# A change to a kernel

A Trainium2 kernel in Tile. Each change is traced through the code before it is run; then its result is given, and at the end why.

## The inputs

From the reference program:

~~~python
D_MODEL = 1024
BATCH = 1
SEQ = 256
DEPTH = 2
CHUNK = 64
D_MIX = D_MODEL
POOL_WINDOWS = (2, 4, 8, 16)
N_POOL_GROUPS = len(POOL_WINDOWS)
D_POOL = D_MIX // 4
POOL_GC = D_POOL // N_POOL_GROUPS
D_SGU = D_MIX // 2
SGU_HEADS = 4
SGU_HD = D_SGU // SGU_HEADS
SGU_BLOCK = 128
D_CONV = D_MIX - D_POOL - D_SGU
CONV_W = 3
D_IN = D_POOL + 2 * D_SGU + 3 * D_CONV
SPLITS = (D_POOL, D_POOL + D_SGU, D_POOL + 2 * D_SGU, D_POOL + 2 * D_SGU + D_CONV, D_POOL + 2 * D_SGU + 2 * D_CONV)
D_FF = (7 * D_MODEL) // 2
N_EXPERTS = 8
TOP_K = 2
N_DENSE = (DEPTH + 1) // 2
N_MOE = DEPTH // 2
EPS = 1e-6
kernel_name = "hybrid_pool_sgu_shortconv_moe"
_drawn_inputs = setup_inputs
def setup_inputs(seed: int = 0) -> dict:
    key = jax.random.key(seed)
    ks = jax.random.split(key, 24)
    def nrm(k, shape, scale):
        return jax.random.normal(k, shape, jnp.float32) * scale
    return {
        "x": nrm(ks[0], (BATCH, SEQ, D_MODEL), 1.0),
        "norm1_g": 1.0 + nrm(ks[1], (DEPTH, D_MODEL), 0.05),
        "w_in": nrm(ks[2], (DEPTH, D_MODEL, D_IN), D_MODEL ** -0.5),
        "pool_w": nrm(ks[3], (DEPTH, N_POOL_GROUPS, POOL_GC, POOL_GC), POOL_GC ** -0.5),
        "pool_scale": 1.0 + nrm(ks[4], (DEPTH, D_POOL), 0.1),
        "sgu_ln_g": 1.0 + nrm(ks[5], (DEPTH, D_SGU), 0.05),
        "sgu_ln_b": nrm(ks[6], (DEPTH, D_SGU), 0.02),
        "sgu_w": nrm(ks[7], (DEPTH, SGU_HEADS, SGU_BLOCK, SGU_BLOCK), SGU_BLOCK ** -0.5),
        "sgu_b": 1.0 + nrm(ks[8], (DEPTH, SGU_HEADS, SGU_BLOCK), 0.05),
        "conv_w": nrm(ks[9], (DEPTH, CONV_W, D_CONV), CONV_W ** -0.5),
        "group_g": 1.0 + nrm(ks[10], (DEPTH, D_MIX), 0.05),
        "w_out": nrm(ks[11], (DEPTH, D_MIX, D_MODEL), D_MIX ** -0.5),
        "norm2_g": 1.0 + nrm(ks[12], (DEPTH, D_MODEL), 0.05),
        "ffn_w_gate": nrm(ks[13], (N_DENSE, D_MODEL, D_FF), D_MODEL ** -0.5),
        "ffn_w_up": nrm(ks[14], (N_DENSE, D_MODEL, D_FF), D_MODEL ** -0.5),
        "ffn_w_down": nrm(ks[15], (N_DENSE, D_FF, D_MODEL), D_FF ** -0.5),
        "router_w": nrm(ks[16], (N_MOE, D_MODEL, N_EXPERTS), D_MODEL ** -0.5),
        "router_b": nrm(ks[17], (N_MOE, N_EXPERTS), 0.01),
        "moe_w_gate": nrm(ks[18], (N_MOE, N_EXPERTS, D_MODEL, D_FF), D_MODEL ** -0.5),
        "moe_w_up": nrm(ks[19], (N_MOE, N_EXPERTS, D_MODEL, D_FF), D_MODEL ** -0.5),
        "moe_w_down": nrm(ks[20], (N_MOE, N_EXPERTS, D_FF, D_MODEL), D_FF ** -0.5),
        "final_g": 1.0 + nrm(ks[21], (D_MODEL,), 0.05),
    }
def setup_inputs(seed=0):
    import zlib
    import numpy as np
    out = dict(_drawn_inputs(seed))
    spreads = {}
    factors = {'sgu_ln_b': 3.386, 'router_b': 4.577}
    for name, (base, spread) in spreads.items():
        noise = np.random.default_rng([zlib.crc32(name.encode()), seed]).standard_normal(out[name].shape)
        drawn = base * np.exp(spread * noise) if base else spread * noise
        out[name] = __import__('jax').numpy.asarray(drawn.astype(out[name].dtype))
    for name, factor in factors.items():
        out[name] = (out[name] * factor).astype(out[name].dtype)
    return out
~~~

## The kernel

This version passes the check below. Parts that the changes do not touch are left out, as marked.

~~~python
from contextlib import ExitStack
import concourse.bass as bass
import concourse.tile as tile
from concourse import mybir
from concourse._compat import with_exitstack
F32 = mybir.dt.float32
F32R = mybir.dt.float32r
BF16 = mybir.dt.bfloat16
I32 = mybir.dt.int32
AF = mybir.ActivationFunctionType
ALU = mybir.AluOpType
AX = mybir.AxisListType
PSUM = bass.MemoryType.PSUM
P = 128
D = 1024
T = 256
NB = T // P
KD = D // P
FF = 3584
NPAN = FF // 512
NE = 8
EPS = 1e-6
PAD = 16
OFF = 1000.0
NEG = -3.0e38
C_PS, C_CW, C_GA, C_GC, C_SB, C_RW = 0, 4, 16, 20, 24, 32
# ... lines 27 to 39 stand in the diff
    mxs = ExitStack()
    mx = mxs.enter_context(tc.tile_pool(name="mx", bufs=1))
    ps = ctx.enter_context(tc.tile_pool(name="ps", bufs=4, space=PSUM))
    def bank(tag, name):
        return ps.tile([P, 512], F32, tag=tag, name=name)
    order = []
    def add_mixer(l):
        order.extend(w_in[l * 8 + i] for i in range(8))
# ... lines 48 to 62 stand in the diff
        for kind, e, n in steps:
            src = {"G": g, "U": u, "D": d}[kind]
            order.extend(src[(e * NPAN + n) * 2 + i] for i in range(2))
    dense_steps, moe_steps = panel_steps(1), panel_steps(NE)
    add_mixer(0)
    add_ffn(dense_steps, w_gate, w_up, w_down)
    add_mixer(1)
    moe0 = 2 * len(order)
    add_ffn(moe_steps, m_gate, m_up, m_down)
# ... lines 72 to 91 stand in the diff
    def w_conv(j, eng=None):
        while pos[1] < min(j, 2 * NW):
# ... lines 94 to 114 stand in the diff
            w_conv(i + NWC)
        h, lo = conv.pop(i)
        return (h.rearrange("p (k n) -> p k n", k=k), lo.rearrange("p (k n) -> p k n", k=k))
    def group(k, n):
        first = pos[2]
        w_conv(first + NWC)
        return [piece(k, True) for _ in range(n)]
    def release(chain, n=NWC):
        with ExitStack() as st:
            for ins in chain:
                st.enter_context(tc.issue_after(ins.ins))
            w_conv(min(pos[2] + NWC, pos[1] + n))
    def mm3(o, xh, xl, wh, wl, start, stop):
        nc.tensor.matmul(o, xh, wh, start=start, stop=False)
        nc.tensor.matmul(o, xl, wh, start=False, stop=False)
        nc.tensor.matmul(o, xh, wl, start=False, stop=stop)
    xs = cst.tile([P, NB, D], F32, name="xs")
    con = cst.tile([P, N_CON], F32, name="con")
    par = cst.tile([P, C_WS], F32, name="par")
    rcnt = mx.tile([P, 2, T], F32, name="rcnt")
    wsT = mx.tile([P, 2, 4, P], F32, name="wsT")
    nc.sync.dma_start(xs[:, 0, :512], x[:P, :512])
    nc.scalar.dma_start(con[:, :P], consts[:, :P])
    nc.scalar.dma_start(par, params[:, :C_WS])
    w_dma(1, lambda: nc.sync.dma_start(xs[:, 0, 512:], x[:P, 512:]))
    nc.sync.dma_start(xs[:, 1], x[P:])
    w_dma(2)
    w_dma(4)
    nc.sync.dma_start(wsT, params[:, C_WS:].rearrange("p (l h i) -> p l h i", l=2, h=4))
    nc.sync.dma_start(con[:, P:], consts[:, P:K_RC])
    nc.sync.dma_start(rcnt, consts[:, K_RC:].rearrange("p (c t) -> p c t", c=2))
    def load_rows(l, eng):
        lnr = mx.tile([P, D], F32, tag="lnr", name=f"lnr{l}")
        eng.dma_start(lnr, rows[l].partition_broadcast(P))
        gbr = mx.tile([P, 512], F32, tag="gbr", name=f"gbr{l}")
        eng.dma_start(gbr, rows_s[l].partition_broadcast(P))
        return lnr, gbr
# ... lines 152 to 157 stand in the diff
    mhalf = cst.tile([P, 2], F32, name="mhalf")
    nc.vector.memset(mhalf, -0.5)
    nc.scalar.copy(mhalf[:, 1:2], mhalf[:, 0:1])
    ones_b = cst.tile([P, P], BF16, name="ones_b")
    nc.vector.memset(ones_b, 1.0)
    tri_b = cst.tile([P, P], BF16, name="tri_b")
    rwg = cst.tile([P, KD, NE], F32, name="rwg")
    def load_rest():
        nc.vector.tensor_copy(tri_b, con[:, K_TRI:K_TRI + P])
        nc.gpsimd.memset(wsT[64:, :, :, :64], 0.0)
        nc.vector.tensor_tensor(scg, par[:, C_PS:C_PS + 4], par[:, C_GA:C_GA + 4], op=ALU.mult)
        nc.vector.tensor_tensor(rwg, par[:, C_RW:C_RW + 64].rearrange("p (k e) -> p k e", k=KD),
                                par[:, C_N2 + 8:C_N2 + 16].unsqueeze(2).to_broadcast([P, KD, NE]), op=ALU.mult)
# ... lines 171 to 176 left out
    rb_t = cst.tile([P, NE], F32, name="rb_t")
    nc.gpsimd.dma_start(rb_t, rb.partition_broadcast(P))
    scg = cst.tile([P, 4], F32, name="scg")
    apad = mx.tile([P, 2, PAD + T], F32, name="apad")
    nc.gpsimd.memset(apad[:, :, :PAD], 0.0)
    s_t = mx.tile([P, 2, PAD + T], F32, name="s_t")
    nc.gpsimd.memset(s_t[:, :, :PAD], 0.0)
    t_t = mx.tile([P, 2, PAD + T], F32, name="t_t")
    nc.gpsimd.memset(t_t[:, :, :PAD], 0.0)
# ... lines 186 to 192 stand in the diff
        return (r, i) if ins else r
    last_junk = []
    def stats(b, nm, ins=False):
        junk = t2(f"junk{nm}{b}", BF16)
        last_junk[:] = [junk]
        ss = [col(f"ss{nm}{b}{i}") for i in range(2)]
        for i in range(2):
            q = slice(i * 512, (i + 1) * 512)
            nc.scalar.activation(junk, xs[:, b, q], AF.Square, scale=1.0 / 32.0, accum_out=ss[i])
        tot = col(f"tot{nm}{b}")
        nc.vector.scalar_tensor_tensor(tot, ss[0], EPS, ss[1], op0=ALU.add, op1=ALU.add)
        if ins:
            return (tot, *rstd_of(tot, f"rs{nm}{b}", True))
        return tot, rstd_of(tot, f"rs{nm}{b}")
    def transpose4(src, i, nm, tag="mm"):
        pt = bank(tag, f"tr{nm}")
        for c in range(4):
            nc.tensor.transpose(pt[:, c * P:(c + 1) * P], src[:, (i * 4 + c) * P:(i * 4 + c + 1) * P], ident)
        return pt
    def split(hi, lo, pt):
        return (nc.scalar.copy(hi, pt),
                nc.vector.tensor_tensor(lo, pt, hi.bitcast(F32), op=ALU.subtract))
    def big(name, dt=F32R):
        return sb.tile([P, KD, T], dt, tag="big", name=name, bufs=4)
# ... lines 217 to 228 left out
    def token_products(acc, hT, lT, groups, between=None):
        k0 = 0
        for gi, n in enumerate(groups):
            ws = group(2, n) if n > 1 else [piece(2)]
            for b in range(NB):
                tk = slice(b * P, (b + 1) * P)
                for j in range(2 * n):
                    kk = k0 + j
                    wh, wl = ws[j // 2]
# ... lines 238 to 241 left out
    def channel_products(acc, hT, lT):
        for c in range(2):
            wh, wl = piece(8)
# ... lines 245 to 260 left out
    def mixer(l, hT, lT, tots, rss, after):
        def token_panel(nm, tag):
            acc = [bank(tag, f"{nm}{l}{b}") for b in range(NB)]
            token_products(acc, hT, lT, (3, 1) if nm == "v" else (1, 1, 1, 1))
            return acc
        def channel_panel(nm, tag="mm"):
# ... lines 267 to 272 left out
        pv = token_panel("v", "dn")
# ... lines 274 to 289 left out
        pu = token_panel("u", "mm")
        us = []
# ... lines 292 to 346 left out
        for b in range(NB):
            pt = transpose4(ybs[b], 0, f"yb{l}{b}", "dn").rearrange("p (c t) -> p c t", c=4)
# ... lines 349 to 352 left out
        py = bank("dn", f"py{l}").rearrange("p (c t) -> p c t", c=2)
# ... lines 354 to 383 left out
        def project(acc, b, k, w, first, last):
            wh, wl = w
            tk = slice(b * P, (b + 1) * P)
            for n in range(2):
                q = slice(n * 512, (n + 1) * 512)
                mm3(acc[b][n], yT[:, k, tk], yTl[:, k, tk], wh[:, 0, q], wl[:, 0, q], first, last)
        def project_out(acc, b, r):
            for n in range(2):
                q = slice(n * 512, (n + 1) * 512)
                nc.vector.scalar_tensor_tensor(xs[:, b, q], acc[b][n], r[b], xs[:, b, q], op0=ALU.mult, op1=ALU.add)
        def accs(tag, nm):
            return [[bank(tag, f"o{nm}{l}{b}{n}") for n in range(2)] for b in range(NB)]
        ab = accs("dn", "b")
# ... lines 397 to 403 left out
        rc_s = group_rstd(sqc, "c")
        aa = accs("mm", "a")
        w = piece(1)
        for b in range(NB):
            project(aa, b, 0, w, True, False)
# ... lines 409 to 415 stand in the diff
            project(aa, b, 1, ws[0], False, True)
            with tc.high_priority():
                project_out(aa, b, ra_s)
            project(ac, b, 6, ws[1], True, False)
            project(ac, b, 7, ws[2], False, True)
# ... lines 421 to 425 left out
            elif b == 0:
                release(ch, 1)
    def dense_ffn(hT, lT, rss, after):
        gact, hTs, acc = {}, {}, {}
# ... lines 430 to 432 left out
        for kind, e, n in dense_steps:
            last = n == NPAN - 1
            if kind == "G" and n == 0:
                pp = [bank("mm", f"G0{b}") for b in range(NB)]
                token_products(pp, hT, lT, (3, 1))
                gs = []
                for b in range(NB):
                    gt = t2(f"sg0{b}")
# ... lines 441 to 443 left out
            elif kind == "G":
                for i in range(2):
                    pp = channel_products(bank("mm", f"G{n}{i}"), hT, lT)
                    gt = t2(f"sg{n}{i}")
# ... lines 448 to 450 left out
            elif kind == "U":
                for i in range(2):
                    pp = channel_products(bank("mm", f"U{n}{i}"), hT, lT)
                    if n == 0:
                        pt = bank("mm", f"gT{i}")
# ... lines 456 to 459 left out
                        gt = t2(f"sgT{i}")
                        nc.vector.tensor_tensor(v(gt), v(pt), rB, op=ALU.mult)
                    else:
                        gt = gact.pop((n, i))
                        nc.gpsimd.tensor_tensor(v(gt), v(gt), rB, op=ALU.mult)
                    nc.vector.tensor_tensor(gt, gt, pp, op=ALU.mult)
                    hh, hl = t2(f"hh{n}{i}", F32R), t2(f"hl{n}{i}", F32R)
                    split(hh, hl, gt)
                    hTs[n, i] = (v(hh), v(hl))
            else:
                if n == 0:
                    for b in range(NB):
                        for i in range(2):
                            acc[b, i] = bank("dn", f"dn{b}{i}")
                k0 = 0
                for g in (1, 3) if last else (1, 1, 1, 1):
                    ws = group(1, g) if g > 1 else [piece(1)]
                    for b in range(NB):
                        tk = slice(b * P, (b + 1) * P)
                        for j, (wh, wl) in enumerate(ws):
                            hh, hl = hTs[n, (k0 + j) // 2]
                            c = (k0 + j) % 2
                            for i in range(2):
                                q = slice(i * 512, (i + 1) * 512)
                                mm3(acc[b, i], hh[:, c, tk], hl[:, c, tk], wh[:, 0, q], wl[:, 0, q],
                                    n == 0 and k0 + j == 0, last and k0 + j == 3)
                        if last and k0 > 0:
                            with tc.high_priority():
                                for i in range(2):
                                    q = slice(i * 512, (i + 1) * 512)
# ... lines 490 to 497 stand in the diff
    selb = cst.tile([P, NB, NE], BF16, name="selb")
    rsx = cst.tile([P, NB, 2], F32R, name="rsx")
    last_pow = []
    def route_block(b, xh, xl):
        pts = [transpose4(xs[:, b], i, f"r{b}{i}") for i in range(2)]
        xT = []
        for i in range(2):
            t = t2(f"rT{b}{i}")
            if i == 0:
                nc.scalar.copy(t, pts[i])
            else:
                nc.vector.tensor_copy(t, pts[i])
            xT.append(t.rearrange("p (c t) -> p c t", c=4))
        _, rs, pw = stats(b, "r", True)
        plt = bank("mm", f"plt{b}")
        for k in range(KD):
            nc.tensor.matmul(plt[:NE, :P], rwg[:, k], xT[k // 4][:, k % 4], start=k == 0, stop=k == KD - 1)
        lt = sb.tile([NE, P], F32, tag="lt", name=f"lt{b}")
        nc.vector.tensor_copy(lt, plt[:NE, :P])
        plb = bank("mm", f"plb{b}")
        nc.tensor.transpose(plb[:, :NE], lt, ident[:NE, :NE])
        nc.vector.scalar_tensor_tensor(lg[:, b], plb[:, :NE], rs, rb_t, op0=ALU.mult, op1=ALU.add)
        li = lg[:, b].unsqueeze(1).to_broadcast([P, NE, NE])
        lj = lg[:, b].unsqueeze(2).to_broadcast([P, NE, NE])
        gt = sb.tile([P, NE, NE], F32, tag="r64", name=f"r_gt{b}", bufs=2)
        eq = sb.tile([P, NE, NE], F32, tag="r64", name=f"r_eq{b}", bufs=2)
        nc.vector.tensor_tensor(gt, li, lj, op=ALU.is_gt)
        nc.vector.tensor_tensor(eq, li, lj, op=ALU.is_equal)
        nc.vector.tensor_tensor(eq, eq, tri8, op=ALU.mult)
        nc.vector.tensor_tensor(gt, gt, eq, op=ALU.add)
        nc.vector.tensor_reduce(rank[:, b].unsqueeze(2), gt, axis=AX.X, op=ALU.add)
        v = nc.vector.tensor_scalar(selb[:, b], rank[:, b], 1.5, None, op0=ALU.is_lt)
        last_pow[:] = [pw]
        a = nc.scalar.copy(xh[:, b], xs[:, b])
        with tc.issue_after(pw.ins):
            nc.gpsimd.tensor_tensor(xl[:, b], xs[:, b], xh[:, b].bitcast(F32), op=ALU.subtract)
        nc.vector.tensor_copy(rsx[:, b, 0:1], rs)
        nc.vector.tensor_tensor(rsx[:, b, 1:2], rs, rsx[:, b, 0:1].bitcast(F32), op=ALU.subtract)
        return a, v
    def keep_warm(n):
        pw = bank("dn", "warm")
        for _ in range(n):
            nc.tensor.matmul(pw, ones_b, last_junk[0], start=True, stop=True)
    def route_slots():
        pr = bank("mm", "prank")
        nc.tensor.matmul(pr[:, 0:8], tri_b, selb[:, 0], start=True, stop=True)
        nc.tensor.matmul(pr[:, 8:16], ones_b, selb[:, 0], start=True, stop=False)
# ... lines 545 to 552 stand in the diff
            return cst.tile([P, NB, NE], F32, name=name)
        def s1(name):
            return cst.tile([P, NB, 1], F32, name=name)
        tmp, hot = s8("r_tmp"), [s8("r_o0"), s8("r_o1")]
        mx = [s1("r_m0"), s1("r_m1")]
        for r in range(2):
            nc.vector.tensor_scalar(hot[r], rank, float(r), None, op0=ALU.is_equal)
            nc.vector.tensor_tensor(tmp, hot[r], lg, op=ALU.mult)
            nc.vector.tensor_reduce(mx[r], tmp, axis=AX.X, op=ALU.add)
        ex, den, p1, p2 = s1("r_ex"), s1("r_den"), s1("r_p1"), s1("r_p2")
        nc.vector.tensor_tensor(ex, mx[1], mx[0], op=ALU.subtract)
        nc.scalar.activation(ex, ex, AF.Exp)
# ... lines 565 to 596 stand in the diff
            for b in range(NB):
                r = S[:, b].rearrange("p j t -> p (j t)")
# ... lines 599 to 718 stand in the diff
        for b in range(NB):
            t = t2(f"xf{nm}{b}")
            nc.gpsimd.tensor_tensor(t, xs[:, b, q[0]], fin_row[0], op=ALU.mult)
            xg.append(t)
        junk = [t2(f"fj{nm}{i}", BF16) for i in range(2)]
        ss = [[col(f"fs{nm}{b}{i}") for i in range(2)] for b in range(NB)]
        for i in range(2):
            for b in range(NB):
                nc.scalar.activation(junk[i], xs[:, b, q[i]], AF.Square, scale=1.0 / 32.0, accum_out=ss[b][i])
        rs = []
        for b in range(NB):
            tot = col(f"ft{nm}{b}")
            nc.vector.scalar_tensor_tensor(tot, ss[b][0], EPS, ss[b][1], op0=ALU.add, op1=ALU.add)
            rs.append(rstd_of(tot, f"fr{nm}{b}"))
        for b in range(NB):
            o = [t2(f"o{nm}{b}{i}") for i in range(2)]
            nc.scalar.activation(o[0], xg[b], AF.Copy, scale=rs[b])
            nc.vector.scalar_tensor_tensor(o[1], xs[:, b, q[1]], rs[b], fin_row[1], op0=ALU.mult, op1=ALU.mult)
            for i in range(2):
                (nc.scalar if i else nc.sync).dma_start(out[b * P:(b + 1) * P, q[i]], o[i])
# ... lines 739 to 761 stand in the diff
                    return res
                for n in range(NPAN):
                    pp = []
                    for wsrc in (m_gate, m_up):
                        pq = bank("mm", f"vp{e}{n}")
                        pp.append(pq)
                        for kh in range(2):
                            ws = conv3(wsrc[(e * NPAN + n) * 2 + kh], 2)
# ... lines 770 to 779 stand in the diff
                    split(hh, hl, pt)
                    for kb in range(2):
                        halves = e == NE - 1 and n == NPAN - 1
                        ws = conv3(m_down[(e * NPAN + n) * 2 + kb], 2 if halves else 1)
                        for j in range(4):
                            kk, i = (j, kb) if halves else (kb * 2 + j // 2, j % 2)
# ... lines 786 to 792 stand in the diff
        st = {}
        def after(b):
            with tc.high_priority():
                ch = scaled_T(b, nm, c0, hT, lT)
# ... lines 797 to 801 left out
    hT, lT, st, after = entry("a", C_N1)
# ... lines 803 to 809 left out
    hT, lT, st, _ = nxt
    nxt = entry("c", C_N1 + 8)
    dense_ffn(hT, lT, of(st, 1), nxt[3])
    hT, lT, st, _ = nxt
    xh = sb.tile([P, NB, D], F32R, tag="big", name="xh", bufs=4)
    xl = sb.tile([P, NB, D], F32R, tag="big", name="xl", bufs=4)
# ... lines 816 to 820 left out
    with tc.high_priority():
        pr = route_slots()
# ... lines 823 to 827 left out
def kernel(**inputs):
# ... lines 829 to 833 left out
    def up_blocks(w):
        n, _, c = w.shape
        a = w.reshape(n, 2, 4, P, c // 512, 512).transpose(0, 4, 1, 3, 2, 5)
        return cc(a).reshape(-1, P, 2048)
    def down_blocks(w):
        n, r, _ = w.shape
# ... lines 840 to 844 left out
    parts = []
    for l in range(2):
        w = wi[l]
        parts += [up_blocks(w[None, :, 768:1280]), up_blocks(w[None, :, 256:768])]
        parts += [col_blocks(w[:, s:s + 256]) for s in (0, 1536, 1792, 1280)]
    par = np.zeros((P, N_PAR), np.float32)
    for l in range(2):
        for c in range(2):
            q = slice(c * P, (c + 1) * P)
# ... lines 854 to 858 left out
        par[:, C_SB + l * 4:C_SB + l * 4 + 4] = f["sgu_b"][l].T
    for c0, nm in ((C_N1, "norm1_g"), (C_N2, "norm2_g")):
        par[:, c0:c0 + 16] = f[nm].reshape(2, KD, P).transpose(2, 0, 1).reshape(P, 16)
    par[:, C_RW:C_RW + 64] = f["router_w"][0].reshape(KD, P, NE).transpose(1, 0, 2).reshape(P, 64)
    par[:, C_WS:] = f["sgu_w"].transpose(3, 0, 1, 2).reshape(P, -1)
    con = np.zeros((P, N_CON + 2 * T), np.float32)
    con[:, K_ID:K_ID + P] = np.eye(P)
# ... lines 866 to 871 stand in the diff
            con[h * 64:(h + 1) * 64, K_RC + c * T:K_RC + (c + 1) * T] = 1.0 / np.minimum(np.arange(T) + 1, win)
    ff_gate, ff_up = (np.concatenate([col_blocks(f[n][0, :, c:c + 256]) for c in range(0, FF, 256)])
                      for n in ("ffn_w_gate", "ffn_w_up"))
    ff_gate[:2] = up_blocks(f["ffn_w_gate"][:, :, :512])
    m_down = down_blocks(f["moe_w_down"][0])
    m_down[-2:] = cc(f["moe_w_down"][0, -1, -512:].reshape(4, P, 2, 512).transpose(2, 1, 0, 3)).reshape(2, P, 2048)
    arrays = {
        "x": f["x"].reshape(T, D),
        "rows": np.stack([np.concatenate([f["sgu_ln_g"][l], f["sgu_ln_b"][l]]) for l in range(2)]
# ... lines 881 to 883 left out
        "consts": con,
        "pool_w": f["pool_w"],
        "rb": f["router_b"][0],
        "w_in": np.concatenate(parts),
# ... lines 888 to 897 left out
    args = [nc.dram_tensor(k, v.shape, mybir.dt.from_np(v.dtype), kind="ExternalInput").ap()
            for k, v in arrays.items()]
    args.append(nc.dram_tensor("out_0_dram", (T, D), F32, kind="ExternalOutput").ap())
# ... lines 901 to 904 left out
~~~

## The check

Each version is built for the chip and then run in the instruction-level simulator with its race detector on. The run must end, and the outputs must be finite and agree with the reference within bounds. A version can fail by a data race, a semaphore race, a deadlock, NaN or inf, wrong values, a read of memory that it has not written, or a refusal by the build. The simulator fills memory that was never written with NaN and refuses most reads of bytes that still belong to an earlier tile. Tile gives a tile its slot at its first write; tiles of one tag take their slots in the order in which the code first writes them, while other ready work may be reordered; a deadlock over slots is found when the kernel is built.

## Change 1, to the kernel above

~~~diff
--- before.py
+++ after.py
@@ -27,13 +27,13 @@
 C_N1, C_N2 = 96, 112
 C_WS = 128
 N_PAR = C_WS + 2 * 4 * P
-K_ID, K_IO, K_TRI, K_T8, K_RC = 0, P, 2 * P, 3 * P, 3 * P + 64
+K_ID, K_IO, K_TRI, K_T8, K_SW, K_RC = 0, P, 2 * P, 3 * P, 3 * P + 64, 4 * P + 64
 N_CON = K_RC
 @with_exitstack
 def trunk_kernel(ctx, tc, x, rows, rows_s, params, consts, pool_w, rb,
                  w_in, w_out, w_gate, w_up, w_down, m_gate, m_up, m_down, out):
     nc = tc.nc
-    NRAW, NWC, NXT = 11, 4, 3
+    NRAW, NWC, NWH = 7, 5, 8
     cst = ctx.enter_context(tc.tile_pool(name="cst", bufs=1))
     wp = ctx.enter_context(tc.tile_pool(name="wp", bufs=2))
     sb = ctx.enter_context(tc.tile_pool(name="sb", bufs=2))
@@ -48,15 +48,19 @@
         order.extend(w_out[l * 4 + i] for i in (1, 2, 0, 3))
     def panel_steps(n_exp):
         steps = []
-        flat = [(e, n) for e in range(n_exp) for n in range(NPAN)]
+        if n_exp == 1:
+            flat = [(0, n) for n in range(NPAN)]
+        else:
+            flat = [(2 * p + j, n) for p in range(n_exp // 2) for n in range(NPAN) for j in range(2)]
         for i, (e, n) in enumerate(flat):
             last = i == len(flat) - 1
             steps.append(("G", e, n))
-            if not last and i > 0:
+            if n_exp == 1 and not last and i > 0:
                 steps.append(("D",) + flat[i - 1])
             steps.append(("U", e, n))
+            if i > 0 and (last or n_exp > 1):
+                steps.append(("D",) + flat[i - 1])
             if last:
-                steps.append(("D",) + flat[i - 1])
                 steps.append(("D", e, n))
         return steps
     def add_ffn(steps, g, u, d):
@@ -72,20 +76,30 @@
     NW = len(order)
     extra = []
     HALF = (0, 2 * NW - 1)
-    raws, conv, pos = {}, {}, [0, 0, 0]
+    raws, conv, pos, slots = {}, {}, [0, 0, 0], {}
+    def raw_tag(i):
+        if extra:
+            j = i - extra[1]
+            if j < 2:
+                return "xo", 2
+            if (j - 2) % (NRAW + 1) == 0 and i < NW - 10:
+                return "rx", 1
+        return "raw", NRAW
     def w_dma(j, between=None):
         while pos[0] < min(j, NW):
             i = pos[0]
-            raws.pop(i - NRAW - NXT - 4, None)
-            if extra and (i < extra[1] + NXT or (i - extra[1] - NXT) % (NRAW + NXT - 1) >= NRAW):
-                t = extra[0].tile([P, 2048], F32, tag="raw2", name=f"raw{i}", bufs=NXT)
-            else:
-                t = wp.tile([P, 2048], F32, tag="raw", name=f"raw{i}", bufs=NRAW)
+            tag, bufs = raw_tag(i)
+            held = slots.setdefault(tag, [])
+            if len(held) >= bufs and 2 * (held[-bufs] + 1) > pos[1]:
+                return
+            held.append(i)
+            pool = wp if tag == "raw" else extra[0]
+            t = pool.tile([P, 2048], F32, tag=tag, name=f"raw{i}", bufs=bufs)
             parts = 2 if i == 0 else 4 if i == NW - 1 else 1
-            for j in range(parts):
-                q = slice(j * 2048 // parts, (j + 1) * 2048 // parts)
+            for j2 in range(parts):
+                q = slice(j2 * 2048 // parts, (j2 + 1) * 2048 // parts)
                 nc.sync.dma_start(t[:, q], order[i][:, q])
-                if between and j == 0:
+                if between and j2 == 0:
                     between()
             raws[i] = t
             pos[0] += 1
@@ -94,21 +108,23 @@
             i = pos[1]
             w_dma(i // 2 + 1)
             r = raws[i // 2][:, (i % 2) * 1024:(i % 2 + 1) * 1024]
-            h = wp.tile([P, 1024], F32R, tag="wh", name=f"wh{i}", bufs=NWC)
+            h = wp.tile([P, 1024], F32R, tag="wh", name=f"wh{i}", bufs=NWH)
             lo = wp.tile([P, 1024], F32R, tag="wl", name=f"wl{i}", bufs=NWC)
             for q in [slice(0, 512), slice(512, 1024)] if i in HALF else [slice(0, 1024)]:
                 nc.scalar.copy(h[:, q], r[:, q])
             e = eng or nc.vector
-            cut = 704 if i >= 2 * NW - 4 else 704 if moe0 <= i < moe0 + 24 else 1024
+            cut = 704 if i >= 2 * NW - 4 else 1024
             e.tensor_tensor(lo[:, :cut], r[:, :cut], h[:, :cut].bitcast(F32), op=ALU.subtract)
             if cut < 1024:
                 nc.gpsimd.tensor_tensor(lo[:, cut:], r[:, cut:], h[:, cut:].bitcast(F32), op=ALU.subtract)
             conv[i] = (h, lo)
             pos[1] += 1
+            if i % 2:
+                raws.pop(i // 2)
     def piece(k, hold=False):
         i = pos[2]
         pos[2] += 1
-        w_dma(i // 2 + NRAW + (NXT if extra else 0))
+        w_dma(NW)
         if hold:
             assert i < pos[1]
         else:
@@ -152,6 +168,7 @@
     mix_rows = [load_rows(0, nc.sync)]
     ident = con[:, K_ID:K_ID + P]
     iotam = con[:, K_IO:K_IO + P]
+    swap = con[:, K_SW:K_SW + P]
     tri8 = con[:, K_T8:K_T8 + 64].rearrange("p (j i) -> p j i", j=8)
     ones = mx.tile([P, P], F32, name="ones")
     nc.vector.memset(ones, 1.0)
@@ -186,7 +203,7 @@
     def col(name):
         return sb.tile([P, 1], F32, tag="col", name=name, bufs=24)
     def t2(name, dt=F32):
-        return sb.tile([P, 512], dt, tag="t2", name=name, bufs=6)
+        return sb.tile([P, 512], dt, tag="t2", name=name, bufs=10)
     def rstd_of(ms, name, ins=False):
         r = col(name)
         i = nc.gpsimd.tensor_tensor(r, ms, mhalf[:, :1], op=ALU.pow)
@@ -409,7 +426,7 @@
         if l == 1:
             mxs.close()
             extra[:] = [ctx.enter_context(tc.tile_pool(name="wx", bufs=1)), pos[0]]
-            w_dma(pos[2] // 2 + NRAW + NXT)
+            w_dma(NW)
         ws = group(1, 3)
         ac = accs("dn", "c")
         for b in range(NB):
@@ -490,8 +507,12 @@
                                     nc.vector.tensor_tensor(xs[:, b, q], acc[b, i], xs[:, b, q], op=ALU.add)
                             release(after(b))
                     k0 += g
-    posm = cst.tile([P, NB, NE], F32, name="posm")
-    comb = cst.tile([P, NB, NE], F32, name="comb")
+    posm = cst.tile([P, NB, NE, 2], F32, name="posm")
+    combx = cst.tile([P, NB, NE, 2], F32R, name="combx")
+    light = cst.tile([P, NE], F32, name="light")
+    heavy = cst.tile([P, NE], F32, name="heavy")
+    nlight = cst.tile([P, NE], F32, name="nlight")
+    cnti = cst.tile([P, NE], I32, name="cnti")
     cmax = cst.tile([P, 1], I32, name="cmax")
     lg = cst.tile([P, NB, NE], F32, name="lg")
     rank = cst.tile([P, NB, NE], F32, name="rank")
@@ -545,8 +566,11 @@
         nc.tensor.matmul(pr[:, 8:16], tri_b, selb[:, 1], start=False, stop=True)
         nc.tensor.matmul(pr[:, 16:24], ones_b, selb[:, 0], start=True, stop=False)
         nc.tensor.matmul(pr[:, 16:24], ones_b, selb[:, 1], start=False, stop=True)
-        nc.vector.scalar_tensor_tensor(posm, selb, -OFF, pr[:, :16].rearrange("p (b e) -> p b e", b=NB),
+        nc.vector.tensor_scalar(light, pr[:, 16:24], 64.5, None, op0=ALU.is_lt)
+        nc.vector.scalar_tensor_tensor(posm[:, :, :, 0], selb, -OFF, pr[:, :16].rearrange("p (b e) -> p b e", b=NB),
                                        op0=ALU.mult, op1=ALU.add)
+        nc.vector.scalar_tensor_tensor(posm[:, :, :, 1], light.unsqueeze(1).to_broadcast([P, NB, NE]), 64.0,
+                                       posm[:, :, :, 0], op0=ALU.mult, op1=ALU.add)
         return pr
     def route_rest(pr):
         def s8(name):
@@ -565,32 +589,45 @@
         nc.vector.tensor_scalar(den, ex, 1.0, None, op0=ALU.add)
         nc.vector.reciprocal(p1, den)
         nc.vector.tensor_tensor(p2, ex, p1, op=ALU.mult)
+        comb = s8("r_comb")
         nc.vector.tensor_tensor(comb, hot[0], p1.to_broadcast([P, NB, NE]), op=ALU.mult)
         nc.vector.tensor_tensor(tmp, hot[1], p2.to_broadcast([P, NB, NE]), op=ALU.mult)
         nc.vector.tensor_tensor(comb, comb, tmp, op=ALU.add)
+        nc.vector.tensor_copy(combx[:, :, :, 0], comb)
+        nc.vector.tensor_tensor(combx[:, :, :, 1], comb, combx[:, :, :, 0].bitcast(F32), op=ALU.subtract)
         cm = cst.tile([P, 1], F32, name="r_cm")
         nc.vector.tensor_reduce(cm, pr[:, 16:24], axis=AX.X, op=ALU.max)
         nc.vector.tensor_copy(cmax, cm)
-    def one_hot(p, iot, nm):
+    def one_hot(p, nm):
         S = sb.tile([P, NB, 2, P], F32R, tag="S", name=f"S{nm}{p}", bufs=1)
-        for b in range(NB):
-            for j in range(2):
-                e = 2 * p + j
-                nc.vector.tensor_scalar(S[:, b, j], iot, posm[:, b, e:e + 1], None, op0=ALU.is_equal)
+        io = iotam.rearrange("p (h t) -> p h t", h=2).unsqueeze(1).to_broadcast([P, 2, 2, 64])
+        for b in range(NB):
+            nc.vector.tensor_tensor(S[:, b].rearrange("p j (h t) -> p j h t", h=2), io,
+                                    posm[:, b, 2 * p:2 * p + 2].unsqueeze(3).to_broadcast([P, 2, 2, 64]),
+                                    op=ALU.is_equal)
         return S
-    def one_hot_T(S, j, nm):
-        ST = sb.tile([P, NB, P], F32R, tag="ST", name=f"ST{nm}", bufs=3)
+    def one_hot_T(S, e, nm):
+        j = e % 2
+        ST = sb.tile([P, NB, P], F32R, tag="ST", name=f"ST{nm}", bufs=4)
         pst = bank("mm", f"pst{nm}")
         for b in range(NB):
             nc.tensor.transpose(pst[:, b * P:(b + 1) * P], S[:, b, j].bitcast(F32), ident)
         for b in range(NB):
             nc.tensor.matmul(pst[:, T:T + 2], S[:, b, j], rsx[:, b], start=b == 0, stop=b == 1)
+        for b in range(NB):
+            nc.tensor.matmul(pst[:, T + 2:T + 4], S[:, b, j], combx[:, b, e], start=b == 0, stop=b == 1)
         nc.scalar.copy(ST, pst[:, :T].rearrange("p (b t) -> p b t", b=NB))
-        rh, rs = col(f"rh{nm}"), sb.tile([P, 1], F32, tag="rsl", name=f"rsl{nm}", bufs=4)
-        nc.vector.tensor_copy(rh, pst[:, T:T + 1])
-        nc.vector.tensor_tensor(rs, rh, pst[:, T + 1:T + 2], op=ALU.add)
-        return ST, rs
-    def gather(S, xh, xl, i, xts, nm, tag="mm"):
+        pv = pst[:, T:T + 4].rearrange("p (s h) -> p s h", h=2)
+        rh = sb.tile([P, 2], F32, tag="rh", name=f"rh{nm}", bufs=2)
+        rs = sb.tile([P, 2], F32, tag="rsl", name=f"rsl{nm}", bufs=4)
+        nc.vector.tensor_copy(rh, pv[:, :, 0])
+        nc.vector.tensor_tensor(rs, rh, pv[:, :, 1], op=ALU.add)
+        et = sb.tile([P, P], F32, tag="et", name=f"et{nm}", bufs=1)
+        nc.vector.scalar_tensor_tensor(et, swap, light[:, e:e + 1], ident, op0=ALU.mult, op1=ALU.add)
+        E = sb.tile([P, P], F32, tag="E", name=f"E{nm}", bufs=4)
+        nc.vector.tensor_scalar(E, et, rs[:, :1], None, op0=ALU.mult)
+        return ST, rs, E
+    def gather(S, xh, xl, i, X, nm, tag="mm"):
         px = bank(tag, f"px{nm}{i}").rearrange("p (c j t) -> p c j t", c=2, j=2)
         for c in range(2):
             q = slice((i * 2 + c) * P, (i * 2 + c + 1) * P)
@@ -599,120 +636,173 @@
                 o = px[:, c].rearrange("p j t -> p (j t)")
                 nc.tensor.matmul(o, xh[:, b, q], r, start=b == 0, stop=False)
                 nc.tensor.matmul(o, xl[:, b, q], r, start=False, stop=b == 1)
-        jobs = [(c, j) for j in range(2) for c in range(2)]
-        for c, j in jobs:
+        for c in range(2):
             g = par[:, C_N2 + 8 + i * 2 + c:C_N2 + 9 + i * 2 + c]
-            nc.scalar.activation(xts[j][:, 0, i * 2 + c], px[:, c, j], AF.Copy, scale=g)
-        for c, j in jobs:
+            nc.scalar.activation(X[0][:, i * 2 + c], px[:, c], AF.Copy, scale=g)
+        for c in range(2):
             g = par[:, C_N2 + 8 + i * 2 + c:C_N2 + 9 + i * 2 + c]
-            nc.vector.scalar_tensor_tensor(xts[j][:, 1, i * 2 + c], px[:, c, j], g,
-                                           xts[j][:, 0, i * 2 + c].bitcast(F32), op0=ALU.mult, op1=ALU.subtract)
-    def xt_tile(e, nm):
-        if e % 3 == 2:
-            return extra[0].tile([P, 2, KD, P], F32R, tag="raw2", name=f"xt{nm}{e}", bufs=NXT)
-        return sb.tile([P, 2, KD, P], F32R, tag="big", name=f"xt{nm}{e}", bufs=4)
-    def y_split(acc, i, nm):
+            nc.vector.scalar_tensor_tensor(X[1][:, i * 2 + c], px[:, c], g,
+                                           X[0][:, i * 2 + c].bitcast(F32), op0=ALU.mult, op1=ALU.subtract)
+    def fold(X, e):
+        q = (slice(None), slice(None), e % 2, slice(64, P))
+        nc.scalar.activation(X[0][q], X[0][q].bitcast(F32), AF.Copy, scale=heavy[:, e:e + 1])
+        nc.vector.scalar_tensor_tensor(X[0][q], X[1][q].bitcast(F32), light[:, e:e + 1], X[0][q].bitcast(F32),
+                                       op0=ALU.mult, op1=ALU.add)
+    def x_tiles(p, nm):
+        if p % 2 and nm == "e":
+            return [extra[0].tile([P, KD, 2, P], F32R, tag="xo", name=f"x{nm}{p}{i}", bufs=2) for i in range(2)]
+        return [sb.tile([P, KD, 2, P], F32R, tag="big", name=f"x{nm}{p}{i}", bufs=4) for i in range(2)]
+    def y_split(acc, rs, i, nm):
         yh, yl = t2(f"yh{nm}{i}", F32R), t2(f"yl{nm}{i}", F32R)
-        split(yh, yl, acc)
+        nc.scalar.activation(yh, acc, AF.Copy, scale=rs[:, 1:2])
+        nc.vector.scalar_tensor_tensor(yl, acc, rs[:, 1:2], yh.bitcast(F32), op0=ALU.mult, op1=ALU.subtract)
         return yh, yl
-    def scatter(e, y, i, ST, nm):
+    def scatter(ys, i, nm):
         q = slice(i * 512, (i + 1) * 512)
         for b in range(NB):
             po = bank("mm", f"po{nm}{b}{i}")
-            nc.tensor.matmul(po, ST[:, b], y[0], start=True, stop=False)
-            nc.tensor.matmul(po, ST[:, b], y[1], start=False, stop=True)
-            nc.vector.scalar_tensor_tensor(xs[:, b, q], po, comb[:, b, e:e + 1], xs[:, b, q],
-                                           op0=ALU.mult, op1=ALU.add)
+            for m, (ST, y) in enumerate(ys):
+                nc.tensor.matmul(po, ST[:, b], y[0], start=m == 0, stop=False)
+                nc.tensor.matmul(po, ST[:, b], y[1], start=False, stop=m == len(ys) - 1)
+            nc.vector.tensor_tensor(xs[:, b, q], po, xs[:, b, q], op=ALU.add)
     fin_row = []
     def moe(xh, xl, pr):
-        gact, hs, hTs, acc, ye = {}, {}, {}, {}, {}
-        xt, ST, rs, Sp = {}, {}, {}, {}
-        def trans(e, n):
-            pt = transpose4(hs.pop((e, n)), 0, f"e{e}{n}")
+        gs, us, hTs, acc = {}, {}, {}, {}
+        X, ST, rs, E, Sp, cnt = {}, {}, {}, {}, {}, {}
+        def turn(e, n):
+            g, u = gs.pop((e, n)), us.pop((e, n))
+            pg, pu = bank("mm", f"gt{e}{n}"), bank("mm", f"ut{e}{n}")
+            for src, o in ((g, pg), (u, pu)):
+                for c in range(4):
+                    q = slice(c * P, (c + 1) * P)
+                    nc.tensor.matmul(o[:, q], src[:, q], E[e], start=True, stop=True)
+            sg, ht = t2(f"esg{e}{n}"), t2(f"eh{e}{n}")
+            nc.scalar.activation(sg, pg, AF.Silu)
+            nc.vector.tensor_tensor(ht, pu, sg, op=ALU.mult)
             hh = t2(f"ehh{e}{n}", F32R).rearrange("p (c t) -> p c t", c=4)
             hl = t2(f"ehl{e}{n}", F32R).rearrange("p (c t) -> p c t", c=4)
-            split(hh, hl, pt.rearrange("p (c t) -> p c t", c=4))
+            h = ht.rearrange("p (c t) -> p c t", c=4)
+            split(hh, hl, h)
+            nc.vector.scalar_tensor_tensor(hh[:, :, 64:], hh[:, :, 64:].bitcast(F32), nlight[:, e:e + 1], h[:, :, 64:],
+                                           op0=ALU.mult, op1=ALU.add)
             hTs[e, n] = (hh, hl)
         def begin(p):
-            Sp[p] = one_hot(p, iotam, "e")
+            Sp[p] = one_hot(p, "e")
+            X[p] = x_tiles(p, "e")
+        def chunks(p, i):
+            gather(Sp[p], xh, xl, i, X[p], f"e{p}", "mm" if p else "dn")
+        def rest(p):
             for e in (2 * p, 2 * p + 1):
-                xt[e] = xt_tile(e, "e")
-        def chunks(p, i):
-            gather(Sp[p], xh, xl, i, (xt[2 * p], xt[2 * p + 1]), f"e{p}", "mm" if p else "dn")
-        def rest(p):
-            for j in range(2):
-                ST[2 * p + j], rs[2 * p + j] = one_hot_T(Sp[p], j, f"e{p}{j}")
+                ST[e], rs[e], E[e] = one_hot_T(Sp[p], e, f"e{e}")
+        def both(e, i):
+            return lambda: [(ST[m], y_split(acc[m][i], rs[m], i, f"e{m}")) for m in (e, e + 1)]
+        def early(ys):
+            r = ys()
+            return lambda: r
+        def third(e, todo):
+            with tc.If(cnt[e] > 64):
+                for o, a, w in todo:
+                    nc.tensor.matmul(o, a, w, start=False, stop=False)
+        mm = nc.tensor.matmul
         with tc.high_priority():
             begin(0)
             for i in range(4):
                 chunks(0, i)
+            nc.vector.tensor_scalar(heavy, light, -1.0, 1.0, op0=ALU.mult, op1=ALU.add)
+            nc.vector.tensor_copy(cnti, pr[:, 16:24])
+            for e in range(2):
+                fold(X[0], e)
+        nc.vector.tensor_scalar(nlight, light, -1.0, None, op0=ALU.mult)
+        for e in range(NE):
+            cnt[e] = nc.values_load(cnti[0:1, e:e + 1], engines=[mybir.EngineType.PE], min_val=0, max_val=T)
         prev = None
+        ready = []
         for kind, e, n in moe_steps:
+            p, j = e // 2, e % 2
             final = e == NE - 1 and n == NPAN - 1
             if kind in "GU":
                 pp = bank("mm", f"{kind}e{e}{n}")
+                todo = []
                 for kh in range(4):
                     wh, wl = piece(2)
                     for k in range(2):
-                        kk = kh * 2 + k
-                        mm3(pp, xt[e][:, 0, kk], xt[e][:, 1, kk], wh[:, k], wl[:, k], kk == 0, kk == KD - 1)
-                    if kh == 1 and prev is None:
+                        mm(pp, X[p][0][:, kh * 2 + k, j], wh[:, k], start=kh + k == 0, stop=False)
+                        todo.append((pp, X[p][1][:, kh * 2 + k, j], wh[:, k]))
+                    for k in range(1 if kh == 3 else 2):
+                        mm(pp, X[p][0][:, kh * 2 + k, j], wl[:, k], start=False, stop=False)
+                    if kh == 1:
+                        if kind == "G" and prev is not None:
+                            turn(*prev)
+                        if ready:
+                            (i, ys), more = ready[0], ready[1:]
+                            scatter(ys(), i, f"e{e}")
+                            ready = [(i2, early(y2)) for i2, y2 in more]
+                third(e, todo)
+                mm(pp, X[p][0][:, KD - 1, j], wl[:, 1], start=False, stop=True)
+                t = t2(f"e{kind}{e}{n}")
+                nc.scalar.copy(t, pp)
+                if kind == "G":
+                    gs[e, n] = t
+                    if j == 1 and p + 1 < NE // 2 and n >= 1:
+                        if n == 1:
+                            begin(p + 1)
+                        elif n < 6:
+                            chunks(p + 1, n - 2)
+                        else:
+                            for e2 in (e + 1, e + 2):
+                                fold(X[p + 1], e2)
+                            rest(p + 1)
+                    if e == NE - 1 and n == 4:
+                        fin = extra[0].tile([P, D], F32, tag="rx", name="fin", bufs=1)
+                        nc.scalar.dma_start(fin, rows[2].partition_broadcast(P))
+                        fin_row[:] = [fin[:, :512], fin[:, 512:]]
+                else:
+                    us[e, n] = t
+                    if e == 0 and n == 0:
+                        route_rest(pr)
                         rest(0)
-                    if kh == 1 and kind == "G" and prev is not None:
-                        trans(*prev)
-                if kind == "G" and e == NE - 2 and n == 3:
-                    fin = extra[0].tile([P, D], F32, tag="raw2", name="fin", bufs=NXT)
-                    nc.scalar.dma_start(fin, rows[2].partition_broadcast(P))
-                    fin_row[:] = [fin[:, :512], fin[:, 512:]]
-                if kind == "G" and e == 0 and n == 4:
-                    route_rest(pr)
-                if kind == "G":
-                    gt = t2(f"esg{e}{n}")
-                    nc.scalar.activation(gt, pp, AF.Silu, scale=rs[e])
-                    gact[e, n] = gt
-                    if e % 2 == 1 and e + 1 < NE and n >= 1:
-                        p = (e + 1) // 2
-                        if n == 1:
-                            begin(p)
-                        elif n < 6:
-                            chunks(p, n - 2)
-                        else:
-                            rest(p)
-                    if n == 1 and e > 0:
-                        for i in range(2):
-                            scatter(e - 1, ye.pop((e - 1, i)), i, ST[e - 1], f"e{e - 1}")
-                else:
-                    ht = t2(f"eh{e}{n}")
-                    nc.vector.scalar_tensor_tensor(ht, pp, rs[e], gact.pop((e, n)), op0=ALU.mult, op1=ALU.mult)
-                    hs[e, n] = ht
                     prev = (e, n)
                 continue
             if n == 0:
                 acc[e] = [bank("dn", f"edn{e}{i}") for i in range(2)]
-            if final:
-                trans(e, n)
             hh, hl = hTs.pop((e, n))
             if final:
-                ys = []
                 for i in range(2):
-                    for j in range(2):
+                    todo = []
+                    for j2 in range(2):
                         wh, wl = piece(2)
                         for k in range(2):
-                            kk = j * 2 + k
-                            mm3(acc[e][i], hh[:, kk], hl[:, kk], wh[:, k], wl[:, k], False, kk == 3)
-                    ys.append(y_split(acc[e][i], i, f"e{e}"))
-                for i in range(2):
-                    scatter(e, ys[i], i, ST[e], f"e{e}")
+                            kk = j2 * 2 + k
+                            mm(acc[e][i], hh[:, kk], wh[:, k], start=False, stop=False)
+                            todo.append((acc[e][i], hl[:, kk], wh[:, k]))
+                        for k in range(2 - j2):
+                            mm(acc[e][i], hh[:, j2 * 2 + k], wl[:, k], start=False, stop=False)
+                    third(e, todo)
+                    mm(acc[e][i], hh[:, 3], wl[:, 1], start=False, stop=True)
+                    ready.append((i, [(ST[e], y_split(acc[e][i], rs[e], i, f"e{e}"))]))
+                for i, ys in ready:
+                    scatter(ys, i, "l")
                 continue
+            todo = []
             for kk in range(4):
                 wh, wl = piece(1)
                 for i in range(2):
                     q = slice(i * 512, (i + 1) * 512)
-                    mm3(acc[e][i], hh[:, kk], hl[:, kk], wh[:, 0, q], wl[:, 0, q],
-                        n == 0 and kk == 0, n == NPAN - 1 and kk == 3)
-            if n == NPAN - 1:
+                    mm(acc[e][i], hh[:, kk], wh[:, 0, q], start=n == 0 and kk == 0, stop=False)
+                    todo.append((acc[e][i], hl[:, kk], wh[:, 0, q]))
+                if kk < 3:
+                    for i in range(2):
+                        mm(acc[e][i], hh[:, kk], wl[:, 0, i * 512:(i + 1) * 512], start=False, stop=False)
+                if kk == 1 and e == NE - 2 and n == NPAN - 1:
+                    turn(*prev)
+            third(e, todo)
+            for i in range(2):
+                mm(acc[e][i], hh[:, 3], wl[:, 0, i * 512:(i + 1) * 512], start=False, stop=n == NPAN - 1)
+            if n == NPAN - 1 and j == 1:
+                ready = [(0, early(both(e - 1, 0))), (1, both(e - 1, 1))]
+            elif n == NPAN - 1 and e == NE - 2:
                 for i in range(2):
-                    ye[e, i] = y_split(acc[e][i], i, f"e{e}")
+                    scatter([(ST[e], y_split(acc[e][i], rs[e], i, f"e{e}"))], i, f"e{e}")
     def finish(nm):
         q = [slice(i * 512, (i + 1) * 512) for i in range(2)]
         xg = []
@@ -739,23 +829,21 @@
     def overflow(xh, xl):
         cm = nc.values_load(cmax[0:1, 0:1], min_val=0, max_val=T)
         with tc.If(cm > P):
-            iot2 = cst.tile([P, P], F32, name="iot2")
-            nc.vector.tensor_scalar(iot2, iotam, float(P), None, op0=ALU.add)
+            nc.vector.tensor_scalar(posm, posm, -float(P), None, op0=ALU.add)
             for e in range(NE):
                 if e % 2 == 0:
-                    S = one_hot(e // 2, iot2, "v")
-                    xts = [xt_tile(e + j, "v") for j in range(2)]
+                    S = one_hot(e // 2, "v")
+                    X = x_tiles(e // 2, "v")
                     for i in range(4):
-                        gather(S, xh, xl, i, xts, f"v{e}")
-                xt = xts[e % 2]
-                ST, rs = one_hot_T(S, e % 2, f"v{e}")
+                        gather(S, xh, xl, i, X, f"v{e}")
+                ST, rs, _ = one_hot_T(S, e, f"v{e}")
                 acc = [bank("dn", f"vdn{e}{i}") for i in range(2)]
                 def conv3(src, k):
                     r = wp.tile([P, 2048], F32, tag="raw", name="vraw", bufs=NRAW)
                     nc.sync.dma_start(r, src)
                     res = []
                     for i in range(2):
-                        h = wp.tile([P, 1024], F32R, tag="wh", name="vwh", bufs=NWC)
+                        h = wp.tile([P, 1024], F32R, tag="wh", name="vwh", bufs=NWH)
                         lo = wp.tile([P, 1024], F32R, tag="wl", name="vwl", bufs=NWC)
                         split(h, lo, r[:, i * 1024:(i + 1) * 1024])
                         res.append((h.rearrange("p (k n) -> p k n", k=k), lo.rearrange("p (k n) -> p k n", k=k)))
@@ -770,10 +858,10 @@
                             for k in range(4):
                                 kk = kh * 4 + k
                                 h, lo = ws[k // 2]
-                                mm3(pq, xt[:, 0, kk], xt[:, 1, kk], h[:, k % 2], lo[:, k % 2], kk == 0, kk == KD - 1)
+                                mm3(pq, X[0][:, kk, e % 2], X[1][:, kk, e % 2], h[:, k % 2], lo[:, k % 2], kk == 0, kk == KD - 1)
                     gt, ht = t2(f"vsg{e}{n}"), t2(f"vh{e}{n}")
-                    nc.scalar.activation(gt, pp[0], AF.Silu, scale=rs)
-                    nc.vector.scalar_tensor_tensor(ht, pp[1], rs, gt, op0=ALU.mult, op1=ALU.mult)
+                    nc.scalar.activation(gt, pp[0], AF.Silu, scale=rs[:, :1])
+                    nc.vector.scalar_tensor_tensor(ht, pp[1], rs[:, :1], gt, op0=ALU.mult, op1=ALU.mult)
                     pt = transpose4(ht, 0, f"v{e}{n}").rearrange("p (c t) -> p c t", c=4)
                     hh = t2(f"vhh{e}{n}", F32R).rearrange("p (c t) -> p c t", c=4)
                     hl = t2(f"vhl{e}{n}", F32R).rearrange("p (c t) -> p c t", c=4)
@@ -786,7 +874,7 @@
                             h, lo = (t[:, j % 2] if halves else t[:, 0, i * 512:(i + 1) * 512] for t in ws[j // 2])
                             mm3(acc[i], hh[:, kk], hl[:, kk], h, lo, n == 0 and kk == 0, n == NPAN - 1 and kk == 3)
                 for i in range(2):
-                    scatter(e, y_split(acc[i], i, f"v{e}"), i, ST, f"v{e}")
+                    scatter([(ST, y_split(acc[i], rs, i, f"v{e}"))], i, f"v{e}")
             finish("v")
     def entry(nm, c0):
         hT, lT = big(f"hT{nm}"), big(f"lT{nm}")
@@ -866,6 +954,7 @@
     con[:, K_IO:K_IO + P] = np.arange(P) - OFF
     con[:, K_T8:K_T8 + 64] = np.tril(np.ones((8, 8)), -1).reshape(1, 64)
     con[:, K_TRI:K_TRI + P] = np.triu(np.ones((P, P)), 1)
+    con[:, K_SW:K_SW + P] = np.roll(np.eye(P), 64, axis=1)
     for c in range(2):
         for h in range(2):
             win = 2 ** (1 + c * 2 + h)
~~~

### Trace

1. Diff in order.
 - Constants: `K_SW` is added and `con` grows 128 columns. `NRAW` 11→7, `NWC` 4→5, `NWH`=8.
 - `panel_steps`: MoE experts are interleaved in pairs, and each D comes one element late.
 - `raw_tag`/`w_dma`: tags `raw` (7), `xo` (2), `rx` (1), with an early return if the old raw is unconverted.
 - `w_conv`/`piece`: `wh` has 8 buffers, `wl` 5; raws are popped after conversion; `w_dma(NW)` everywhere.
 - `t2` 6→10 buffers. At l == 1 the pool `wx` opens and `extra[1]` is `pos[0]`.
 - Routing: `posm` and `combx` gain a last dim; `light`, `heavy`, `nlight`, `cnti` are added.
 - `one_hot`, `one_hot_T`, `gather`, `fold`, `x_tiles`, `y_split`, `scatter` are rewritten.
 - `moe`: `turn`, `third` under `tc.If`, deferred scatter, `fin` in tag `rx`.
 - `overflow`: shifts `posm`. Host: writes the `K_SW` columns.

2. Space. `raw` −32 KiB, `wh` +16, `wl` +4, `t2` +8. `wx` holds xo 16 + rx 8 = 24 KiB, equal to the old `raw2` 3×8. `E`/`et` add 2.5 KiB, `ST` 1, `con` 0.5, against `iot2` −0.5. Growth is near zero.

3. Do the doubled positions select correctly? `iotam` is arange−1000. A selected token holds pos−1000 in half 0; a light expert (count ≤ 64) holds pos+64−1000 in half 1, matching columns 64..127. Unselected values are nonnegative and match nothing. For heavy experts both halves hold the same value, giving the plain one-hot. Closed.

4. Light arithmetic. `fold` puts the low part in slots 64..127; `E` is rs·(I+swap), so `src.T @ E` sums the halves. In `turn`, hh·(−1)+h gives the low part there, and for heavy hh·0+h gives h rounded again. `scatter` adds both slots through the same `ST` column. `swap` comes from `np.roll(np.eye(P), 64, axis=1)`, written on the host and covered by the DMA `consts[:, P:K_RC]`, as `K_RC` is now 4P+64+P. `4 * P + 64` ends `K_SW` plus 128 exactly only if K_RC ≥ K_SW+P: K_SW is 3P+64, and K_RC is 4P+64, which is K_SW+128. Closed.

5. Correction to step 4: `K_T8` is 3P, `K_SW` is 3P+64, `K_RC` is 4P+64. No overlap, and the conclusion stands.

6. PSUM in `one_hot_T`: transposes, then group T:T+2, then group T+2:T+4, each finished before the next starts. The Trainium skill's PSUM page says `first_mm` clears bits, not data, so the finished values stay. In the MoE both experts of a pair hold 2+2 `dn` banks. The next pair's `acc[2]` is first written at D(2,0), after G(3,0) has split half 1 of the old accumulators. Closed.

7. `t2` ring of 10 around a pair's end: sg,ht,hh,hl(1,6), g20, u20, four y tiles. Next come four tiles of turn(2,0), replacing those of (1,6), already read by D(1,6); then four y tiles over g20,u20 and two y tiles that scatter 0 has read. No cycle.

8. Do eight `wh` suffice for the late reads in `third`? The fourth piece, base+3, converts up to base+7, whose `wh` slot was base−1, already read. Its `wl` slot was base+2, whose reads are traced. Piece base+4 is called only after `third`. Closed.

9. Can `w_conv` find its raw missing? For raw r, `w_dma` needs raw r−7 or an earlier one converted, which `pos[1]` = 2r already implies. Closed.

10. Tag `rx`, one buffer: it serves raws with `(j - 2) % (NRAW + 1) == 0 and i < NW - 10`, and also `fin`. Which rx raws come after `fin`? Lengths: mixer 12, dense 7·6 = 42, mixer 12, MoE 56·6 = 336, so NW = 402. The rx raws lie at every 8th index below 392.

11. `fin` is traced at `if e == NE - 1 and n == 4:`, kind G. The steps left after G(7,4) are U74, D64, G65, U65, D74, G75, U75, D65, G66, U66, D75, G76, U76, D66, D76: 15 steps, 30 raws. So G(7,4) ends at raw 372 exclusive, and its last piece is 743.

12. How far has `w_dma` gone then? Before piece 743 converts, `pos[1]` is 742+5 = 747, so raws through 372 are converted. Seven `raw` slots and one `rx` slot hold at most eight unconverted raws: 373..380. So `pos[0]` is at most 381 when `fin` is written.

13. `extra[1]`: with ordinary pieces up to 128, `pos[1]` is 132, the test 2·(pos0−6) ≤ 132 admits raw 72, and `extra[1]` = 73. Then rx raws are 75, 83, …, 379, 387. Lines 397 to 403 are left out, so 71 or 72 is conceivable. The range 381..391 has eleven indices and the period is 8, so every residue leaves at least one rx raw after `fin`.

14. Does the `w_dma` guard stop it? `slots["rx"]` never records `fin`. For raw 387, `held[-1]` is 379, converted long before, so the tile is taken from `rx` after `fin`. The first-write order in the tag is raw379, fin, raw387, on a single slot.

15. Who releases `fin`? Its readers are in `finish`: `xs[:, b, q[0]], fin_row[0]` and the product with `fin_row[1]`. Both use `xs` after all scatters, including those after the final D(7,6). Those need raws 387 and beyond. Raw 387 needs the slot of `fin`; `fin` needs `finish`; `finish` needs the weights of raw 387. That is a cycle.

16. Can reordering escape? First writes within a tag keep code order, so raw 387 cannot go ahead of `fin`. A PE-only `tc.If` in `third` stays an unsettled builder matter, but nothing printed refutes it.

17. Forecast: the slot cycle on `rx` is certain for every schedule and every residue of `extra[1]`, and would be found when the kernel is built. The other places close.

Verdict before the run: it deadlocks (chance of passing: 5 in 100).

### Result

The version deadlocked.

~~~text
DeadlockException: Deadlock detected!
Tile raw387_13038 (needed by I-13039, InstDMACopy from kernel.py::101) is waiting for a slot of tag 'rx' of pool 'wx' (bufs=1); all of that tag's slots are held by fin_12875.
Tile raw395_13261 (needed by I-13262, InstDMACopy from kernel.py::101) is waiting for a slot of tag 'raw' of pool 'wp' (bufs=7); all of that tag's slots are held by raw388_13056, raw389_13085, raw390_13103, raw391_13131, raw392_13168, raw393_13198, raw394_13216.
If the tiles on a line above must be live at the same time, raise bufs= for their tag or give some of them another tag.
  line 990, in kernel: with tile.TileContext(nc) as tc:
~~~

## Trying a fix

Steps 14 and 15 found this: raw387_13038 waits behind fin_12875 in the single `rx` slot. The line for raw395_13261 follows, because raw388 to raw394 wait behind raw387. The repair must keep every `rx` raw ahead of `fin`; steps 11 and 12 bound those below 381, or `NW - 21`.

~~~diff
--- before.py
+++ after.py
@@ -83,5 +83,5 @@
             if j < 2:
                 return "xo", 2
-            if (j - 2) % (NRAW + 1) == 0 and i < NW - 10:
+            if (j - 2) % (NRAW + 1) == 0 and i < NW - 21:
                 return "rx", 1
         return "raw", NRAW
~~~

Raw 379 remains the last raw in `rx` and precedes `fin`, while raw 387 moves to tag `raw`. There raw r needs at most the slot of r−7, whose conversion precedes it, so seven slots suffice. Prefetch after `fin` is one raw shallower; space and earlier tile order are unchanged. The remaining risk is a fault hidden behind the deadlock: the conditional matmuls, the folded arithmetic or the overflow path. These looked sound when recounted. Chance of passing: 82 in 100.

The patched version passed the check.

The run confirms that ending `rx` use below `NW - 21` removes the cycle and that no second fault stops the check; the patched version was not run on a chip. It cures the fault. After `fin` the prefetched raws have only the seven `raw` slots, since `fin` holds the `rx` slot to the end. "The repair must keep every `rx` raw ahead of `fin`" is too strong: a tag of its own for `fin`, given the space, would also break the cycle.

## Why change 1 failed

Within a tag, first writes keep code order, and a slot stays taken until the last reader of its tile. The check's description states the order, and the message shows the slot still held. Before the change `fin` used tag `raw2` with `NXT` = 3 buffers, so its long life left two slots through which later raws could pass. The change put it in a tag with one buffer.

On a chip. The build stops while the instructions are being ordered, so no program exists and nothing reaches a chip.

The trace in hindsight. The forecast before the run was right. Steps 10 to 15 decided it and hold, except for three words of step 14: raw 379 was not "converted long before". The guard admits raw 387 only when `pos[1]` has reached 760, which is when raw 379 has just been converted. That is still after `fin`, which is written with `pos[1]` at 748, so the order in step 14 stands. Step 4 first gives `K_RC` as 4P+64+P, which is false; it is 4P+64, as step 5 says. Step 1's "`w_dma(NW)` everywhere" is too wide, for `w_conv` still calls `w_dma(i // 2 + 1)`. Step 13 rested on left-out lines for `extra[1]`, and step 15 on the left-out call of `finish` after the scatters. The result bears out both: the waiting raw has the residue that 73 gives, and `fin` keeps its slot. Step 16's question about `third` is not settled by the failure, but the patched version has the same `third` and passed the check.

To carry over. When a long-lived tile shares a one-buffer tag with a stream of prefetched tiles, compare the index already prefetched at its first write with the last stream index still given that tag. A stream tile that comes after it in the tag deadlocks if the long-lived tile's last reader depends on that stream tile. Check too whether the prefetch guard counts the long-lived tile at all.
